# Hybrid layer stack with feed-forward, state-space and latent-attention mixer, and gated inputs

A Trainium2 kernel in Tile, and a series of changes to it. Each change is traced through the code, then its result is given.

The residual `h` is eight tiles of 128 features by 512 tokens, and every matmul weight arrives as a planned unit on the sync queue in `p_raw`. ScalarE and VectorE split each unit into an F32R part `hi` and a remainder `lo`, and TensorE forms each product with a unit from three matmuls per 128-row block in one PSUM bank. `Norm` puts the gain on the operands before the matmul and applies the per-token factor `r`, or its spread form `rb`, to the result. `slots` and `banks` hand out single-buffer tags from a first-in first-out list, and the framework makes the next tile of a tag wait for all accessors of the previous one. `merge` only sets the order in which two generators write their instructions.

## The inputs

The reference program's inputs, by name, type and shape:

~~~text
x: float32 [1, 512, 1024]
p: float32 [2, 1, 512, 256]
positions: int32 [1, 512]
ffn1_norm: float32 [2, 1024]
ffn1_w_in: float32 [2, 1024, 5632]
ffn1_w_out: float32 [2, 2816, 1024]
mix_norm: float32 [2, 1024]
w_in_mix: float32 [2, 1024, 3280]
conv_w: float32 [2, 4, 1536]
conv_b: float32 [2, 1536]
dt_bias: float32 [2, 16]
a_log: float32 [2, 16]
d_skip: float32 [2, 16]
ssd_norm: float32 [2, 1024]
q_a_norm: float32 [2, 384]
w_q_b: float32 [2, 384, 1536]
kv_a_norm: float32 [2, 256]
w_kv_b: float32 [2, 256, 2048]
w_out_mix: float32 [2, 2048, 1024]
ffn2_norm: float32 [2, 1024]
ffn2_w_in: float32 [2, 1024, 5632]
ffn2_w_out: float32 [2, 2816, 1024]
ple_norm: float32 [2, 1024]
w_ple_gate: float32 [2, 1024, 1024]
w_ple_proj: float32 [2, 256, 1024]
final_norm: float32 [1024]
~~~

## The kernel

This version passes the check below. Parts that the changes do not touch are left out, as marked.

~~~python
from collections import deque
from contextlib import ExitStack
import concourse.bass as bass
import concourse.tile as tile
from concourse import mybir
from concourse._compat import with_exitstack
from concourse.masks import make_identity
F32 = mybir.dt.float32
F32R = mybir.dt.float32r
BF16 = mybir.dt.bfloat16
I32 = mybir.dt.int32
AF = mybir.ActivationFunctionType
ALU = mybir.AluOpType
AX = mybir.AxisListType
P = 128
T = 512
NC4 = T // P
D = 1024
KD = D // P
FF = 2816
KF = FF // P
EPS = 1e-6
HS = 16
DSSM = 1024
CONV = 1536
QL = 384
KVL = 256
HM = 8
O_XBC = 1024
O_DT = O_XBC + CONV
O_QA = O_DT + HS
O_KV = O_QA + QL
O_KR = O_KV + KVL
SCALE = 192.0 ** -0.5
NEG = -1e30
NSLOT = 76
NRAW = 3
NW = 3
LOOK_DMA = 5
LOOK_SPLIT = 2
TWO_PI = 6.283185307179586
C1 = 6.28125
C2 = 0.0019340515136718750
C3 = 1.2556659849e-06
class _Buf:
    __slots__ = ("ap", "tag", "pool")
    def __init__(self, ap, tag, pool):
        self.ap, self.tag, self.pool = ap, tag, pool
    def __getitem__(self, k):
        return self.ap[k]
    @property
    def f(self):
        return self.ap if self.ap.dtype == F32 else self.ap.bitcast(F32)
class _Slots:
    def __init__(self, pool, n, prefix):
        self.pool, self.free, self.n, self.low = pool, deque(f"{prefix}{i}" for i in range(n)), 0, n
    def get(self, dt=F32, shape=(P, T)):
        assert self.free, "no buffer is free"
        tag = self.free.popleft()
        self.low = min(self.low, len(self.free))
        self.n += 1
        return _Buf(self.pool.tile(list(shape), dt, tag=tag, name=f"{tag}_{self.n}"), tag, self)
    def put(self, *bufs):
        for b in bufs:
            self.free.append(b.tag)
@with_exitstack
def kernel_body(ctx: ExitStack, tc: tile.TileContext, a: dict, out: bass.AP):
    nc = tc.nc
    L = a["ffn1_norm"].shape[0]
    const = ctx.enter_context(tc.tile_pool(name="const", bufs=1))
    slots = _Slots(ctx.enter_context(tc.tile_pool(name="slots", bufs=1)), NSLOT, "s")
    banks = _Slots(
        ctx.enter_context(tc.tile_pool(name="banks", bufs=1, space=bass.MemoryType.PSUM)), 8, "b"
    )
    p_raw = ctx.enter_context(tc.tile_pool(name="p_raw", bufs=NRAW))
    p_hi = ctx.enter_context(tc.tile_pool(name="p_hi", bufs=NW))
    p_lo = ctx.enter_context(tc.tile_pool(name="p_lo", bufs=NW))
    small = ctx.enter_context(tc.tile_pool(name="small", bufs=2))
    def S(dt=F32, shape=(P, T)):
        return slots.get(dt, shape)
    def B(dt=F32):
        return banks.get(dt)
    uid = [0]
    def sm(tag, shape, dt=F32, bufs=None):
        uid[0] += 1
        return small.tile(list(shape), dt, tag=tag, name=f"{tag}_{uid[0]}", bufs=bufs)
    mm = nc.tensor.matmul
    tr = nc.tensor.transpose
    V = nc.vector
    A = nc.scalar
    G = nc.gpsimd
    units = []
    def unit(key, nk, cols, *loads):
        units.append((key, nk, cols, loads))
    def kview(w, k0, nk, c0, n):
        return w[k0 * P:(k0 + nk) * P, c0:c0 + n].rearrange("(k p) f -> p k f", p=P)
    def plan_ffn(i, nm, w_in, w_out):
        for f in range(KF):
            unit((i, nm, "g", f), KD, P, (None, kview(w_in, 0, KD, f * P, P)))
            unit((i, nm, "u", f), KD, P, (None, kview(w_in, 0, KD, FF + f * P, P)))
        for m in range(KD):
            for k0 in range(0, KF, 8):
                nk = min(8, KF - k0)
                unit((i, nm, "o", m, k0), nk, P, (None, kview(w_out, k0, nk, m * P, P)))
    def plan_in(i, key, c0):
        unit((i, key), KD, P, (None, kview(a["w_in_mix"][i], 0, KD, c0, P)))
    def plan_z(i, g):
        for k0 in range(0, KD, 2):
            unit((i, "z", g, k0), 2, 512, (None, kview(a["w_in_mix"][i], k0, 2, g * 512, 512)))
    def plan_qk(i, h):
        unit((i, "qn", h), 3, P, (None, kview(a["w_q_b"][i], 0, 3, h * 192, P)))
        unit((i, "kn", h), 2, P, (None, kview(a["w_kv_b"][i], 0, 2, h * 256, P)))
    def plan_rv(i, q):
        wq = a["w_q_b"][i].rearrange("(k p) (h e) -> p k h e", p=P, e=192)
        unit((i, "qr", q), 3, 256,
             *[((k, h), wq[:, k, 4 * q + h, 128:192]) for k in range(3) for h in range(4)])
        wk = a["w_kv_b"][i].rearrange("(k p) (h e) -> p k h e", p=P, e=256)
        unit((i, "v", q), 2, 512,
             *[((k, None), wk[:, k, 4 * q:4 * q + 4, 128:256]) for k in range(2)])
    def plan_so(i, m):
        unit((i, "so", m), 8, P, (None, kview(a["w_out_mix"][i], 0, 8, m * P, P)))
    def plan_mo(i, q, m2):
        unit((i, "mo", q, m2), 4, 256, (None, kview(a["w_out_mix"][i], 8 + 4 * q, 4, m2 * 256, 256)))
# ... lines 124 to 159 left out
        plan_ffn(i, "f2", a["ffn2_w_in"][i], a["ffn2_w_out"][i])
        for m in range(KD):
            unit((i, "pg", m), KD, P, (None, kview(a["w_ple_gate"][i], 0, KD, m * P, P)))
            unit((i, "pp", m), 2, P, (None, kview(a["w_ple_proj"][i], 0, 2, m * P, P)))
    for i in range(L):
        plan_layer(i)
    loaded, split = [], []
    later = deque()
    def load_one():
        for _ in range(4 if len(loaded) > 2 else 0):
            if later:
                later.popleft()()
        key, nk, cols, loads = units[len(loaded)]
        raw = p_raw.tile([P, 1024], F32, tag="raw", name=f"raw{len(loaded)}")
        v = raw[:, :nk * cols].rearrange("p (k f) -> p k f", k=nk)
        for where, src in loads:
            if where is None:
                dst = v
            elif isinstance(where, slice):
                dst = v[:, :, where]
            else:
                k, h = where
                if h is None:
                    dst = v[:, k].rearrange("p (h e) -> p h e", h=4)
                else:
                    dst = v[:, k, h * 64:(h + 1) * 64]
            nc.sync.dma_start(out=dst, in_=src)
        loaded.append((raw, nk, cols))
    def small_load(out, in_):
        later.append(lambda: nc.sync.dma_start(out=out, in_=in_))
    def split_one():
        j = len(split)
        while len(loaded) <= j:
            load_one()
        raw, nk, cols = loaded[j]
        n = nk * cols
        hi = p_hi.tile([P, 1024], F32R, tag="hi", name=f"hi{j}")
        lo = p_lo.tile([P, 1024], F32R, tag="lo", name=f"lo{j}")
        A.copy(hi[:, :n], raw[:, :n])
        V.tensor_tensor(lo[:, :n], raw[:, :n], hi[:, :n].bitcast(F32), op=ALU.subtract)
        loaded[j] = None
        split.append((hi[:, :n].rearrange("p (k f) -> p k f", k=nk),
                      lo[:, :n].rearrange("p (k f) -> p k f", k=nk)))
    taken = [0]
    def weights(key):
        j = taken[0]
        assert units[j][0] == key, (units[j][0], key)
        taken[0] += 1
        while len(loaded) < min(j + 1 + LOOK_DMA, len(units)):
            load_one()
        while len(split) < min(j + 1 + LOOK_SPLIT, len(units)):
            split_one()
        got, split[j] = split[j], None
        return got
    ident = const.tile([P, P], F32, name="ident")
    make_identity(nc, ident)
    ident_r = const.tile([P, P], F32R, name="ident_r")
    V.tensor_copy(ident_r, ident)
    ones = const.tile([P, P], F32, name="ones")
    V.memset(ones, 1.0)
    half = const.tile([P, 16], F32, name="half")
    V.memset(half, -0.5)
    gain0 = const.tile([KD, P], F32, name="gain0")
    nc.sync.dma_start(out=gain0, in_=a["ffn1_norm"][0].rearrange("(k p) -> k p", p=P))
    x0 = []
    for m in range(KD):
        t = S()
        nc.sync.dma_start(out=t.ap.rearrange("p (c f) -> p c f", c=NC4),
                          in_=a["x"][0, :, m * P:(m + 1) * P].rearrange("(c p) f -> p c f", p=P))
        x0.append(t)
        if m == 3:
            load_one()
    load_one()
    vecs = []
    VR = {"ffn1_norm": 0, "mix_norm": 8, "ffn2_norm": 16, "ple_norm": 24, "conv_b": 32, "conv_w": 44,
          "q_a_norm": 92, "kv_a_norm": 95, "final": 97}
    for i in range(L):
        vr = const.tile([P, P], F32, name=f"vr{i}")
        G.memset(vr, 0.0)
        for nm, n in (("ffn1_norm", 8), ("mix_norm", 8), ("ffn2_norm", 8), ("ple_norm", 8), ("conv_b", 12),
                      ("q_a_norm", 3), ("kv_a_norm", 2)):
            small_load(vr[VR[nm]:VR[nm] + n, :], a[nm][i].rearrange("(k p) -> k p", p=P))
        small_load(vr[44:92, :], a["conv_w"][i].rearrange("w (j p) -> (w j) p", p=P))
        small_load(vr[97:105, :], a["final_norm"].rearrange("(k p) -> k p", p=P))
        vecs.append(vr)
    hb = []
    for i in range(L):
        row = {}
        for nm in ("dt_bias", "a_log", "d_skip"):
            t = const.tile([P, HS], F32, name=f"{nm}{i}")
            small_load(t, a[nm][i:i + 1, :].to_broadcast([P, HS]))
            row[nm] = t
        hb.append(row)
    inv = const.tile([P, 32], F32, name="inv")
    small_load(inv, a["rope_inv"][0:1, :].to_broadcast([P, 32]))
    pos_i = const.tile([4, P], I32, name="pos_i")
    small_load(pos_i, a["positions"].rearrange("b (c p) -> (b c) p", p=P))
    tri = const.tile([P, P], F32, name="tri")
    stri = const.tile([P, P], F32, name="stri")
    G.affine_select(out=tri, in_=ones, compare_op=ALU.is_ge, fill=0.0, base=0, pattern=[[1, P]],
                    channel_multiplier=-1)
    G.affine_select(out=stri, in_=ones, compare_op=ALU.is_gt, fill=0.0, base=0, pattern=[[-1, P]],
                    channel_multiplier=1)
    stri_r = const.tile([P, P], F32R, name="stri_r")
    V.tensor_copy(stri_r, stri)
    mk_l = const.tile([P, P], BF16, name="mk_l")
    mk_r = const.tile([P, P], BF16, name="mk_r")
    G.memset(mk_l, 0.0)
    G.memset(mk_r, 0.0)
    G.memset(mk_l[0:1, 0:64], 1.0)
    G.memset(mk_r[0:1, 64:128], NEG)
    vec = []
    for i in range(L):
        t = const.tile([P, P], F32, name=f"vec{i}")
        vec.append(t)
    def make_vec(i):
        b = B()
        tr(b[:, :P], vecs[i], ident)
        A.copy(vec[i], b[:, :P])
        banks.put(b)
    def vcol(i, nm, k):
        c = VR[nm] + k
        return vec[i][:, c:c + 1]
    def acc_wx(b, w, X, k0=0, first=True, last=True, cs=slice(None)):
        hi, lo = w
        nk = hi.shape[1]
        for kk in range(nk):
            xh, xl = X[k0 + kk]
            st, en = first and kk == 0, last and kk == nk - 1
            mm(b, lhsT=hi[:, kk, cs], rhs=xh, start=st, stop=False)
            mm(b, lhsT=hi[:, kk, cs], rhs=xl, start=False, stop=False)
            mm(b, lhsT=lo[:, kk, cs], rhs=xh, start=False, stop=en)
    def acc_xw(b, w, kk, xp, c, first, last):
        hi, lo = w
        xh, xl = xp
        cs = slice(c * P, (c + 1) * P)
        mm(b, lhsT=xh[:, cs], rhs=hi[:, kk], start=first, stop=False)
        mm(b, lhsT=xl[:, cs], rhs=hi[:, kk], start=False, stop=False)
        mm(b, lhsT=xh[:, cs], rhs=lo[:, kk], start=False, stop=last)
    def halves(src, hi, lo):
        A.copy(hi, src)
        V.tensor_tensor(lo, src, hi.bitcast(F32), op=ALU.subtract)
    class Norm:
        def __init__(self, n, gain=None, dim=D):
            self.n, self.gain, self.dim, self.k, self.X, self.acc = n, gain, dim, 0, [], None
        def add(self, src, operand=True):
            self.add_operand(src, operand)
            self.add_square(src)
        def add_operand(self, src, operand=True):
            k = self.k
            self.k += 1
            if operand:
                hi, lo = S(F32R), S(F32R)
                w = self.gain(k)
                A.activation(hi.ap, src, AF.Copy, scale=w)
                V.scalar_tensor_tensor(out=lo.ap, in0=src, scalar=w, in1=hi.f, op0=ALU.mult, op1=ALU.subtract)
                self.X.append((hi, lo))
            else:
                y = S()
                A.activation(y.ap, src, AF.Copy, scale=self.gain(k))
                self.X.append(y)
        def add_square(self, src):
            if self.acc is None:
                self.acc = S()
                A.activation(self.acc.ap, src, AF.Square)
            else:
                sq = S()
                A.activation(sq.ap, src, AF.Square)
                V.tensor_tensor(self.acc.ap, self.acc.ap, sq.ap, op=ALU.add)
                slots.put(sq)
        @property
        def ops(self):
            return [(h.ap, l.ap) for h, l in self.X]
        def stats(self, prior=None):
            b = B()
            bv = b.ap.rearrange("p (c e) -> p c e", c=8)
            for c in range(NC4):
                mm(bv[:, c, :], lhsT=self.acc[:, c * P:(c + 1) * P], rhs=ones[:, :64], start=True, stop=True)
            slots.put(self.acc)
            v = sm("nv", [P, NC4], bufs=4)
            if prior is None:
                V.tensor_scalar(v, bv[:, 0:NC4, 0], 1.0 / self.dim, EPS, op0=ALU.mult, op1=ALU.add)
            else:
                r2 = sm("nr2", [P, NC4], bufs=4)
                V.tensor_tensor(r2, prior, prior, op=ALU.mult)
                V.tensor_tensor(v, bv[:, 0:NC4, 0], r2, op=ALU.mult)
                V.tensor_scalar(v, v, 1.0 / self.dim, EPS, op0=ALU.mult, op1=ALU.add)
            banks.put(b)
            r = sm("nr", [P, NC4], bufs=6)
            G.tensor_tensor(r, v, half[:, :NC4], op=ALU.pow)
            if prior is not None:
                r3 = sm("nr", [P, NC4], bufs=6)
                V.tensor_tensor(r3, r, prior, op=ALU.mult)
                r = r3
            self.r = r
        def spread(self):
            b = B()
            for c in range(NC4):
                tr(b[:, c * P:(c + 1) * P], self.r[:, c:c + 1].to_broadcast([P, P]), ident)
            self.rb = S()
            A.copy(self.rb.ap, b.ap)
            banks.put(b)
        def drop(self, rb=True):
            for h, l in self.X:
                slots.put(h, l)
            if rb and self.rb is not None:
                slots.put(self.rb)
        rb = None
    def gain(i, nm):
        return lambda k: vcol(i, nm, k)
    h = []
    def ffn(i, nm, norm, nxt, start=lambda: None, tables=lambda: None):
        hid = []
        def evac(bg, bu):
            g = S()
            V.tensor_tensor(g.ap, bg.ap, norm.rb.ap, op=ALU.mult)
            banks.put(bg)
            A.activation(g.ap, g.ap, AF.Silu)
            V.tensor_tensor(g.ap, bu.ap, g.ap, op=ALU.mult)
            banks.put(bu)
            hi, lo = S(F32R), S(F32R)
            halves(g.ap, hi.ap, lo.ap)
            slots.put(g)
            hid.append((hi, lo))
        X = norm.ops
        held = []
        for f in range(KF):
            bg, bu = B(), B()
            acc_wx(bg.ap, weights((i, nm, "g", f)), X)
            if f == 0:
                start()
                norm.stats()
            if f == 2:
                norm.spread()
            acc_wx(bu.ap, weights((i, nm, "u", f)), X)
            held.append((bg, bu))
            if f >= 2:
                for pair in held:
                    evac(*pair)
                held = []
            if f == 4:
                tables()
        norm.drop(rb=False)
        H = [(p.ap, q.ap) for p, q in hid]
        for m in range(KD):
            b = B()
            for k0 in range(0, KF, 8):
                acc_wx(b.ap, weights((i, nm, "o", m, k0)), H, k0, k0 == 0, k0 + 8 >= KF)
            t = S()
            V.scalar_tensor_tensor(out=t.ap, in0=b.ap, scalar=0.5, in1=norm.rb.ap, op0=ALU.mult, op1=ALU.mult)
            banks.put(b)
            V.tensor_tensor(h[m].ap, h[m].ap, t.ap, op=ALU.add)
            slots.put(t)
            nxt.add(h[m].ap)
        slots.put(norm.rb)
        for p, q in hid:
            slots.put(p, q)
    cos2 = const.tile([P, NC4, 2, 32], F32, name="cos2")
    sin2 = const.tile([P, NC4, 2, 32], F32, name="sin2")
    def rope_tables():
        pf = sm("pf", [4, P], bufs=1)
        V.tensor_copy(pf, pos_i)
        b = B()
        tr(b[:, 0:4], pf, ident[0:4, 0:4])
        post = sm("post", [P, 4], bufs=1)
        V.tensor_copy(post, b[:, 0:4])
        banks.put(b)
        s = S()
        ang, n, r, w = (s[:, k * 128:(k + 1) * 128] for k in range(4))
        for c in range(NC4):
            V.tensor_scalar(ang[:, c * 32:(c + 1) * 32], inv, post[:, c:c + 1], None, op0=ALU.mult)
        big = 12582912.0
        V.tensor_scalar(n, ang, 1.0 / TWO_PI, big, op0=ALU.mult, op1=ALU.add)
        V.tensor_scalar(n, n, big, None, op0=ALU.subtract)
        V.scalar_tensor_tensor(out=r, in0=n, scalar=-C1, in1=ang, op0=ALU.mult, op1=ALU.add)
        V.scalar_tensor_tensor(out=r, in0=n, scalar=-C2, in1=r, op0=ALU.mult, op1=ALU.add)
        V.scalar_tensor_tensor(out=r, in0=n, scalar=-C3, in1=r, op0=ALU.mult, op1=ALU.add)
        V.tensor_scalar(r, r, 3.1415925, -3.1415925, op0=ALU.min, op1=ALU.max)
        rv = r.rearrange("p (c e) -> p c e", c=NC4)
        A.activation(sin2[:, :, 0, :], rv, AF.Sin)
        A.activation(w, r, AF.Sin, scale=0.5)
        V.tensor_scalar(sin2[:, :, 1, :], sin2[:, :, 0, :], -1.0, None, op0=ALU.mult)
        V.tensor_tensor(w, w, w, op=ALU.mult)
        wv = w.rearrange("p (c e) -> p c e", c=NC4)
        V.tensor_scalar(cos2[:, :, 0, :], wv, -2.0, 1.0, op0=ALU.mult, op1=ALU.add)
        V.tensor_copy(cos2[:, :, 1, :], cos2[:, :, 0, :])
        slots.put(s)
    def rotate(src, cosv, sinv, n):
        t1, t2 = S(), S()
        v1 = t1[:, :n * 64].rearrange("p (n e) -> p n e", n=n)
        v2 = t2[:, :n * 64].rearrange("p (n e) -> p n e", n=n)
        V.tensor_tensor(v1, src, cosv, op=ALU.mult)
        V.tensor_tensor(v2, src, sinv, op=ALU.mult)
        G.tensor_tensor(v1[:, :, 0:32], v1[:, :, 0:32], v2[:, :, 32:64], op=ALU.add)
        G.tensor_tensor(v1[:, :, 32:64], v1[:, :, 32:64], v2[:, :, 0:32], op=ALU.add)
        slots.put(t2)
        return t1, v1
    def merge(dense, sparse, every):
        due = every
        for dt in dense:
            due -= dt
            while sparse is not None and due <= 0:
                due += every
                if next(sparse, None) is None:
                    sparse = None
        if sparse is not None:
            for _ in sparse:
                pass
    def mixer(i, norm, nxt):
        X = norm.ops
# ... lines 470 to 473 left out
        def in_group(key):
            b = B()
            acc_wx(b.ap, weights((i, key)), X)
            return b
# ... lines 478 to 483 left out
        def conv_a(j, b):
            x, y = S(), S()
            V.tensor_tensor(x.ap, b.ap, norm.rb.ap, op=ALU.mult)
            banks.put(b)
            wc = lambda t: vcol(i, "conv_w", t * 12 + j)
            A.activation(y.ap, x.ap, AF.Identity, bias=vcol(i, "conv_b", j), scale=wc(3))
            for s in (1, 2, 3):
                V.scalar_tensor_tensor(out=y[:, s:], in0=x[:, :T - s], scalar=wc(3 - s), in1=y[:, s:],
                                       op0=ALU.mult, op1=ALU.add)
            slots.put(x)
            A.activation(y.ap, y.ap, AF.Silu)
            return y
# ... lines 496 to 508 left out
        def over_c(t):
            return t[:, None, :].to_broadcast([P, NC4, HS])
# ... lines 511 to 526 left out
        V.tensor_tensor(e, e, u, op=ALU.mult)
        V.tensor_tensor(ln, ln, e, op=ALU.subtract)
        dt = sm("d_dt", s16)
        V.tensor_tensor(dt, ln, mx, op=ALU.add)
        dA = sm("d_dA", s16)
        V.tensor_scalar(eA, eA, -1.0, None, op0=ALU.mult)
# ... lines 533 to 540 left out
        b = B()
        for k, tm in enumerate((tri, stri, ones)):
            mm(b[:, k * 64:(k + 1) * 64], lhsT=tm, rhs=dA.rearrange("p c e -> p (c e)"), start=True, stop=True)
        b10 = in_group(("x", 10))
        dec = sm("d_dec", [P, 3, NC4, HS])
# ... lines 546 to 551 left out
        def c_rows(t):
            return t.rearrange("p c j e -> p c (j e)")
        kt, kv_ = rotate(dv[:, :, 16:80], c_rows(cos2), c_rows(sin2), NC4)
        slots.put(drt)
        kd = [S(F32R), S(F32R)]
        kdv = [t.ap.rearrange("p (c j e) -> p c j e", c=NC4, j=2) for t in kd]
        for j in range(2):
            A.copy(kdv[0][:, :, j], kv_)
            V.tensor_tensor(kdv[1][:, :, j], kv_, kdv[0][:, :, j].bitcast(F32), op=ALU.subtract)
        slots.put(kt)
        def key_rows():
            st["kr"] = []
            for t in kd:
                b = B(F32R)
                for c in range(NC4):
                    tr(b[:, c * P:(c + 1) * P], t[:, c * P:(c + 1) * P], ident_r)
                r = S(F32R)
                A.copy(r.ap, b.f)
                banks.put(b)
                slots.put(t)
                st["kr"].append(r)
        def x_tile(j):
            b = in_group(("x", j))
            return conv_a(j, b)
        zs = [[None] * NC4, [None] * NC4]
        def z_dense(g):
            bz = [B() for _ in range(NC4)]
            for k0 in range(0, KD, 2):
                w = weights((i, "z", g, k0))
                for kk in range(2):
                    for c in range(NC4):
                        acc_xw(bz[c].ap, w, kk, X[k0 + kk], c, k0 + kk == 0, k0 + kk == KD - 1)
                    yield 2.6
            for c in range(NC4):
                zs[g][c] = S()
                A.activation(zs[g][c].ap, bz[c].ap, AF.Silu, scale=norm.r[:, c:c + 1])
                banks.put(bz[c])
        def hv(t):
            return t.rearrange("p (e d) -> p e d", d=64)
        def hb8(t, c, g):
            return t[:, c, g * 8:(g + 1) * 8, None].to_broadcast([P, 8, 64])
        yT = []
        def ssd(g, xc):
            b = B()
            for c in range(NC4):
                tr(b[:, c * P:(c + 1) * P], Bt[g][:, c * P:(c + 1) * P], ident)
            Bk = S()
            A.copy(Bk.ap, b.ap)
            banks.put(b)
            yield 1
            b = B()
            for c in range(NC4):
                cs = slice(c * P, (c + 1) * P)
                mm(b[:, cs], lhsT=Bt[g][:, cs], rhs=Ct[g][:, cs], start=True, stop=True)
            cb = S()
            cbv = cb.ap.rearrange("p (c e) -> p c e", c=NC4)
# ... lines 608 to 630 left out
            def seg_rows(c, q):
                sh, sl = S(F32R), S(F32R)
                hs = slice(g * 8 + q * 4, g * 8 + q * 4 + 4)
                tb = tri[:, None, :].to_broadcast([P, 4, P])
                for eng, s, d in ((V, sh, dAh), (G, sl, dAl)):
                    eng.tensor_tensor(s.ap.rearrange("p (e l) -> p e l", e=4), tb,
                                      d.bitcast(F32)[:, c, hs, None].to_broadcast([P, 4, P]), op=ALU.mult)
                return sh, sl
            def seg(c, rows):
                sh, sl = rows
                b = B()
                mm(b.ap, lhsT=stri_r, rhs=sh.ap, start=True, stop=False)
                mm(b.ap, lhsT=stri_r, rhs=sl.ap, start=False, stop=True)
                slots.put(sh, sl)
                M = S()
                A.activation(M.ap, b.ap, AF.Exp)
                banks.put(b)
                mv = M.ap.rearrange("p (e l) -> p e l", e=4)
                V.tensor_tensor(mv, mv, cbv[:, c, None, :].to_broadcast([P, 4, P]), op=ALU.mult)
                return M
# ... lines 651 to 676 left out
            def scaled(c, r):
                t = xsd[c]
                V.scalar_tensor_tensor(out=t.ap, in0=t.ap, scalar=r, in1=wn[g].ap, op0=ALU.mult, op1=ALU.mult)
            late = None
            for n, (c, q) in enumerate(todo):
# ... lines 682 to 707 left out
                for hh in range(8):
                    M = Ms[c, hh // 4]
                    mm(by[:, hh * 64:(hh + 1) * 64], lhsT=M[:, (hh % 4) * P:(hh % 4 + 1) * P],
                       rhs=xdt[c][:, hh * 64:(hh + 1) * 64], start=True, stop=True)
                slots.put(Ms.pop((c, 0)), Ms.pop((c, 1)), xdt[c])
                if late is not None:
                    scaled(*late)
                late = (c, finish(c, bo, by))
# ... lines 716 to 719 left out
            for j in range(4):
                b = B()
                for c in range(NC4):
                    tr(b[:, c * P:(c + 1) * P], xsd[c][:, j * P:(j + 1) * P], ident)
                hi, lo = S(F32R), S(F32R)
                halves(b.ap, hi.ap, lo.ap)
                banks.put(b)
                yT.append((hi, lo))
                yield 1
            slots.put(*xsd)
        xc0 = [x_tile(j) for j in range(4)]
        for _ in z_dense(0):
            pass
        key_rows()
        xc1 = []
        def dense_b():
            for j in range(4, 8):
                b = B()
                w = weights((i, ("x", j)))
                for k in range(KD):
                    acc_wx(b.ap, (w[0][:, k:k + 1], w[1][:, k:k + 1]), X, k, k == 0, k == KD - 1)
                    if k % 2:
                        yield 1.3
                xc1.append(conv_a(j, b))
            yield from z_dense(1)
        merge(dense_b(), ssd(0, xc0), 1.6)
        qn = Norm(3, gain(i, "q_a_norm"), QL)
        kn = Norm(2, gain(i, "kv_a_norm"), KVL)
        def dense_c():
            for nm, nn, cnt in (("q", qn, 3), ("kv", kn, 2)):
                for j in range(cnt):
                    b = B()
                    w = weights((i, (nm, j)))
                    for k in range(KD):
                        acc_wx(b.ap, (w[0][:, k:k + 1], w[1][:, k:k + 1]), X, k, k == 0, k == KD - 1)
                        if k % 2:
                            yield 1.3
                    nn.add(b.ap)
                    banks.put(b)
                if nm == "kv":
                    qn.stats(norm.r)
            sq = sm("sq", [P, NC4])
            V.tensor_scalar(sq, qn.r, SCALE, None, op0=ALU.mult)
            nsq = sm("nsq", [P, NC4])
            V.tensor_scalar(nsq, qn.r, -SCALE, None, op0=ALU.mult)
            st["sq"], st["nsq"] = sq, nsq
        merge(dense_c(), ssd(1, xc1), 1.0)
        kn.stats(norm.r)
        norm.drop()
        Q, Kv = qn.ops, kn.ops
        qh, kh, qrow, vv = {}, {}, {}, {}
        def dense_rv(q):
            w = weights((i, "qr", q))
            q2 = []
            for c in range(NC4):
                b = B()
                for k in range(3):
                    acc_xw(b[:, :256], w, k, Q[k], c, k == 0, k == 2)
                rc = cos2[:, c].rearrange("p j e -> p (j e)")[:, None, :].to_broadcast([P, 4, 64])
                rs = sin2[:, c].rearrange("p j e -> p (j e)")[:, None, :].to_broadcast([P, 4, 64])
                t, tv = rotate(b[:, :256].rearrange("p (n e) -> p n e", n=4), rc, rs, 4)
                banks.put(b)
                s = S(F32R)
                sv = s.ap.rearrange("p (n j e) -> p n j e", n=4, j=2)
                A.copy(sv[:, :, 0], tv)
                V.tensor_tensor(sv[:, :, 1], tv, sv[:, :, 0].bitcast(F32), op=ALU.subtract)
                slots.put(t)
                q2.append(s)
                yield 1.0
            if kn.rb is None:
                kn.spread()
            w = weights((i, "v", q))
            for c in range(NC4):
                b = B()
                for k in range(2):
                    acc_xw(b.ap, w, k, Kv[k], c, k == 0, k == 1)
                hi, lo = S(F32R), S(F32R)
                r = kn.r[:, c:c + 1]
                A.activation(hi.ap, b.ap, AF.Copy, scale=r)
                V.scalar_tensor_tensor(out=lo.ap, in0=b.ap, scalar=r, in1=hi.f, op0=ALU.mult, op1=ALU.subtract)
                banks.put(b)
                vv[q, c] = (hi, lo)
                yield 1.3
            for n in range(4):
                b = B(F32R)
                for c in range(NC4):
                    tr(b[:, c * P:(c + 1) * P], q2[c][:, n * P:(n + 1) * P], ident_r)
                s = S(F32R)
                A.copy(s.ap, b.f)
                banks.put(b)
                qrow[4 * q + n] = s
            slots.put(*q2)
            yield 0.9
        def dense_qk(hd):
            b = B()
            acc_wx(b.ap, weights((i, "qn", hd)), Q)
            hi, lo = S(F32R), S(F32R)
            halves(b.ap, hi.ap, lo.ap)
            banks.put(b)
            qh[hd] = (hi, lo)
            yield 1.9
            b = B()
            acc_wx(b.ap, weights((i, "kn", hd)), Kv)
            t = S()
            V.tensor_tensor(t.ap, b.ap, kn.rb.ap, op=ALU.mult)
            banks.put(b)
            hi, lo = S(F32R), S(F32R)
            halves(t.ap, hi.ap, lo.ap)
            slots.put(t)
            kh[hd] = (hi, lo)
            yield 1.3
# ... lines 831 to 873 left out
        def values(hd, pt):
# ... lines 875 to 891 left out
            mo[hd] = (hi, lo)
        def attend(heads):
            todo = [(hd, qb) for hd in heads for qb in range(NC4)]
            pend, done = deque(), deque()
            pts = {}
            def behind():
                hd, qb, pr = pend.popleft()
                if qb == 0:
                    pts[hd] = [[S(F32R) for _ in range(3)] for _ in range(2)]
                flip(hd, qb, pr, pts[hd])
                if qb == NC4 - 1:
                    done.append(hd)
            def value():
                hd = done.popleft()
                values(hd, pts.pop(hd))
            for hd, qb in todo:
                if done and qb == 1:
                    value()
                pend.append((hd, qb, scores(hd, qb)))
                if qb == NC4 - 1:
                    slots.put(*qh.pop(hd), *kh.pop(hd), qrow.pop(hd))
                if len(pend) > 2:
                    behind()
                yield 1
            while pend:
                behind()
                yield 1
            while done:
                value()
                yield 1
            for c in range(NC4):
                slots.put(*vv.pop((heads[0] // 4, c)))
        def add_h(m, b):
            V.tensor_tensor(h[m].ap, b.ap, h[m].ap, op=ALU.add)
            banks.put(b)
        def dense_so():
            Y = [(p.ap, q.ap) for p, q in yT]
# ... lines 929 to 942 left out
        def dense_mo(q, last):
            O = [tuple(t.ap for t in mo[4 * q + n]) for n in range(4)]
            for m2 in range(4):
                w = weights((i, "mo", q, m2))
                for j in range(2):
                    b = B()
                    acc_wx(b.ap, w, O, cs=slice(j * P, (j + 1) * P))
                    yield 2.6
                    add_h(2 * m2 + j, b)
                    if last:
                        nxt.add(h[2 * m2 + j].ap)
                if not last and m2 == 0:
                    yield from dense_qk(6)
                    yield from dense_qk(7)
            for n in range(4):
                slots.put(*mo.pop(4 * q + n))
        def run(gen):
            for _ in gen:
                pass
        run(dense_rv(0))
        run(dense_qk(0))
        run(dense_qk(1))
        merge(dense_so(), attend(range(0, 4)), 2.5)
        run(dense_rv(1))
        run(dense_qk(4))
        run(dense_qk(5))
        merge(dense_mo(0, False), attend(range(4, 8)), 1.3)
        qn.drop()
        kn.drop()
        slots.put(*st["kr"])
        run(dense_mo(1, True))
    def ple_load(i):
        ps = [S(), S()]
        for k in range(2):
            nc.sync.dma_start(out=ps[k].ap.rearrange("p (c f) -> p c f", c=NC4),
                              in_=a["p"][i, 0, :, k * P:(k + 1) * P].rearrange("(c p) f -> p c f", p=P))
        return ps
    def ple(i, norm, nxt, ps, last):
        pT = []
        for k in range(2):
            b = B()
            for c in range(NC4):
                tr(b[:, c * P:(c + 1) * P], ps[k][:, c * P:(c + 1) * P], ident)
            hi, lo = S(F32R), S(F32R)
            halves(b.ap, hi.ap, lo.ap)
            banks.put(b)
            slots.put(ps[k])
            pT.append((hi, lo))
        X = norm.ops
        Y = [(p.ap, q.ap) for p, q in pT]
        def evac(m, bg, bp):
            g = S()
            V.tensor_tensor(g.ap, bg.ap, norm.rb.ap, op=ALU.mult)
            banks.put(bg)
            A.activation(g.ap, g.ap, AF.Sigmoid)
            V.tensor_tensor(g.ap, bp.ap, g.ap, op=ALU.mult)
            banks.put(bp)
            V.tensor_tensor(h[m].ap, h[m].ap, g.ap, op=ALU.add)
            slots.put(g)
            nxt.add(h[m].ap, operand=not last)
        held = []
        for m in range(KD):
            bg, bp = B(), B()
            acc_wx(bg.ap, weights((i, "pg", m)), X)
            if m == 0:
                norm.stats()
            acc_wx(bp.ap, weights((i, "pp", m)), Y)
            held.append((m, bg, bp))
            if m == 1:
                norm.spread()
            if m >= 1:
                for t in held:
                    evac(*t)
                held = []
        norm.drop()
        for p, q in pT:
            slots.put(p, q)
    if True:
        b = B()
        tr(b[:, :KD], gain0, ident[0:KD, 0:KD])
        g0 = const.tile([P, KD], F32, name="g0")
        V.tensor_copy(g0, b[:, :KD])
        banks.put(b)
        n1 = Norm(KD, lambda k: g0[:, k:k + 1])
        xb = deque()
        def keep(n):
            while len(xb) > n:
                b = xb.popleft()
                t = S()
                (A.copy if len(h) % 2 else V.tensor_copy)(t.ap, b.ap)
                banks.put(b)
                h.append(t)
        for m in range(KD):
            b = B()
            for c in range(NC4):
                tr(b[:, c * P:(c + 1) * P], x0[m][:, c * P:(c + 1) * P], ident)
            n1.add_operand(b.ap)
            slots.put(x0[m])
            xb.append(b)
            if m == 3:
                split_one()
        keep(6)
        def start():
            while later:
                later.popleft()()
            keep(0)
            for t in h:
                n1.add_square(t.ap)
        def tables():
            for i in range(L):
                make_vec(i)
            rope_tables()
        nxt = n1
        for i in range(L):
            nm = Norm(KD, gain(i, "mix_norm"))
            ffn(i, "f1", nxt, nm, *([] if i else [start, tables]))
            n2 = Norm(KD, gain(i, "ffn2_norm"))
            mixer(i, nm, n2)
            n3 = Norm(KD, gain(i, "ple_norm"))
            ps = ple_load(i)
            ffn(i, "f2", n2, n3)
            last = i == L - 1
            nxt = Norm(KD, gain(i, "final") if last else gain(i + 1, "ffn1_norm"))
            ple(i, n3, nxt, ps, last)
        nxt.stats()
        for c in range(NC4):
            for hf in range(2):
                b = B()
                for j in range(4):
                    tr(b[:, j * P:(j + 1) * P], nxt.X[hf * 4 + j][:, c * P:(c + 1) * P], ident)
                o = S()
                if hf:
                    V.tensor_scalar(o.ap, b.ap, nxt.r[:, c:c + 1], None, op0=ALU.mult)
                else:
                    A.activation(o.ap, b.ap, AF.Copy, scale=nxt.r[:, c:c + 1])
                banks.put(b)
                nc.sync.dma_start(out=out[0, c * P:(c + 1) * P, hf * 512:(hf + 1) * 512], in_=o.ap)
                slots.put(o)
    assert taken[0] == len(units)
_INS = ['x', 'p', 'positions', 'ffn1_norm', 'ffn1_w_in', 'ffn1_w_out', 'mix_norm', 'w_in_mix', 'conv_w', 'conv_b',
        'dt_bias', 'a_log', 'd_skip', 'ssd_norm', 'q_a_norm', 'w_q_b', 'kv_a_norm', 'w_kv_b', 'w_out_mix',
        'ffn2_norm', 'ffn2_w_in', 'ffn2_w_out', 'ple_norm', 'w_ple_gate', 'w_ple_proj', 'final_norm']
def kernel(**inputs):
    import numpy as _np
    import concourse.bacc as _bacc
    import concourse.tile as _tile
    from concourse import mybir as _mybir
    from concourse.bass_utils import run_bass_kernel_spmd as _run
    nc = _bacc.Bacc("TRN2", target_bir_lowering=False, num_devices=1)
    arrays, aps = {}, {}
    host = {name: _np.ascontiguousarray(inputs[name]) for name in _INS}
    host["rope_inv"] = (10000.0 ** (-_np.arange(0, 64, 2) / 64.0)).astype(_np.float32)[None, :]
    for name, v in host.items():
        arrays[f"in_{name}_dram"] = v
        aps[name] = nc.dram_tensor(f"in_{name}_dram", v.shape, _mybir.dt.from_np(v.dtype), kind="ExternalInput").ap()
    shape = host["x"].shape
    o = nc.dram_tensor("out_0_dram", shape, _mybir.dt.float32, kind="ExternalOutput").ap()
    with _tile.TileContext(nc, schedule_with_timeline_sim=True) as tc:
        kernel_body(tc, aps, o)
    r = _run(nc, [arrays], core_ids=[0])
    return r.results[0]["out_0_dram"]
~~~

## The check

Each version is built for the chip and then run in the instruction-level simulator with its race detector on. The run must end, and the outputs must be finite and agree with the reference within bounds. A version can fail by a data race (a PSUM bank conflict among them), a semaphore race, a deadlock, NaN or inf, wrong values, a read of memory that it has not written, or a refusal by the build. The simulator fills memory that was never written with NaN and refuses most reads of bytes that still belong to an earlier tile. Tile gives a tile its slot at its first write; tiles of one tag take their slots in the order in which the code first writes them, while other ready work may be reordered; a deadlock over slots is found when the kernel is built.

## Change 1, to the kernel above

~~~diff
--- before.py
+++ after.py
@@ -166,7 +166,7 @@
     loaded, split = [], []
     later = deque()
     def load_one():
-        for _ in range(4 if len(loaded) > 2 else 0):
+        for _ in range(8):
             if later:
                 later.popleft()()
         key, nk, cols, loads = units[len(loaded)]
@@ -368,7 +368,7 @@
     def gain(i, nm):
         return lambda k: vcol(i, nm, k)
     h = []
-    def ffn(i, nm, norm, nxt, start=lambda: None, tables=lambda: None):
+    def ffn(i, nm, norm, nxt, start=lambda: None):
         hid = []
         def evac(bg, bu):
             g = S()
@@ -397,8 +397,6 @@
                 for pair in held:
                     evac(*pair)
                 held = []
-            if f == 4:
-                tables()
         norm.drop(rb=False)
         H = [(p.ap, q.ap) for p, q in hid]
         for m in range(KD):
@@ -1024,38 +1022,26 @@
         V.tensor_copy(g0, b[:, :KD])
         banks.put(b)
         n1 = Norm(KD, lambda k: g0[:, k:k + 1])
-        xb = deque()
-        def keep(n):
-            while len(xb) > n:
-                b = xb.popleft()
-                t = S()
-                (A.copy if len(h) % 2 else V.tensor_copy)(t.ap, b.ap)
-                banks.put(b)
-                h.append(t)
         for m in range(KD):
             b = B()
             for c in range(NC4):
                 tr(b[:, c * P:(c + 1) * P], x0[m][:, c * P:(c + 1) * P], ident)
             n1.add_operand(b.ap)
+            t = S()
+            (A.copy if m % 2 else V.tensor_copy)(t.ap, b.ap)
+            banks.put(b)
             slots.put(x0[m])
-            xb.append(b)
-            if m == 3:
-                split_one()
-        keep(6)
+            h.append(t)
         def start():
-            while later:
-                later.popleft()()
-            keep(0)
             for t in h:
                 n1.add_square(t.ap)
-        def tables():
             for i in range(L):
                 make_vec(i)
             rope_tables()
         nxt = n1
         for i in range(L):
             nm = Norm(KD, gain(i, "mix_norm"))
-            ffn(i, "f1", nxt, nm, *([] if i else [start, tables]))
+            ffn(i, "f1", nxt, nm, *([] if i else [start]))
             n2 = Norm(KD, gain(i, "ffn2_norm"))
             mixer(i, nm, n2)
             n3 = Norm(KD, gain(i, "ple_norm"))
@@ -1097,7 +1083,7 @@
         aps[name] = nc.dram_tensor(f"in_{name}_dram", v.shape, _mybir.dt.from_np(v.dtype), kind="ExternalInput").ap()
     shape = host["x"].shape
     o = nc.dram_tensor("out_0_dram", shape, _mybir.dt.float32, kind="ExternalOutput").ap()
-    with _tile.TileContext(nc, schedule_with_timeline_sim=True) as tc:
+    with _tile.TileContext(nc) as tc:
         kernel_body(tc, aps, o)
     r = _run(nc, [arrays], core_ids=[0])
     return r.results[0]["out_0_dram"]
~~~

The change issues up to eight queued small loads per `load_one`, moves the table building into `start`, copies each transposed `x0` bank into `h` at once, and drops the timeline-simulation scheduling option. Two things are to be checked: whether every `later` load read by `make_vec` and `rope_tables` is issued before `start` runs, and whether each bank is returned only after both `n1.add_operand` and the `h` copy are written.

`later` receives nine entries per layer in the `vecs` loop, three per layer in the `hb` loop, then `inv` and `pos_i`. That is 12L + 2: 14 for one layer, 26 for two. Both `load_one` calls among the `x0` loads come before these loops. The first `weights` call raises `len(loaded)` from 2 to 6 through `min(j + 1 + LOOK_DMA, len(units))`, so four calls stand before `start()` and pop up to 32 entries. A queue of up to two layers is then empty, and `pos_i`, its last entry, is issued before `make_vec` and `rope_tables` read anything.

In the `x0` loop `n1.add_operand(b.ap)` writes two instructions that read the bank, the copy into `t` is the third, and only then `banks.put(b)` returns the tag. The tag comes round after eight `B()` calls, and its next first write waits for those readers. `x0[m]` goes back after its transposes, and the loop peaks at 25 of 76 slots.

Verdict: it passes the check.

Result: the version passed the check.

## Change 2, on top of change 1

~~~diff
--- before.py
+++ after.py
@@ -166,7 +166,7 @@
     loaded, split = [], []
     later = deque()
     def load_one():
-        for _ in range(8):
+        for _ in range(3):
             if later:
                 later.popleft()()
         key, nk, cols, loads = units[len(loaded)]
~~~

The change lowers the number of queued small loads that each `load_one` call issues from eight to three. Two things are to be checked: whether all rows of `vr` are loaded by code that precedes the transpose in `make_vec`, and whether the loads of `inv` and `pos_i` are issued before `rope_tables` reads them.

`later` is filled in this order: nine `vr` loads per layer, three `hb` loads per layer, then `inv` and `pos_i`, so 12L + 2 entries and never fewer than 14. Two `load_one` calls happen among the `x0` loads, while `later` is still empty. The first `weights` call brings `len(loaded)` from 2 to 6, and the split loop needs only three loaded units. Four calls of three entries pop 12. For one layer these include all nine `vr` loads. For two layers the second `vr` has only three of its nine, but `G.memset(vr, 0.0)` has written every row, so `make_vec` would transpose zeros: wrong data, yet written memory.

`inv` and `pos_i` are the last two entries, so both are still in `later` when `start()` runs. `rope_tables` opens with `V.tensor_copy(pf, pos_i)`. `pos_i` has no memset, and its only writer is the load that a later `load_one` issues. `inv` is missing as well, but it is read only after `post`, so the read of unwritten `pos_i` is met first.

Verdict: it reads memory that it has not written, or goes out of bounds.

Result: the version read memory that it had not written, or went out of bounds.

~~~text
RuntimeError: Attempt to read data for sbuf tensor pos_i_120 (id: 30) accessed memory that's uninitialized
~~~

## Change 3, to the kernel above

~~~diff
--- before.py
+++ after.py
@@ -216,7 +216,7 @@
     ident_r = const.tile([P, P], F32R, name="ident_r")
     V.tensor_copy(ident_r, ident)
     ones = const.tile([P, P], F32, name="ones")
-    V.memset(ones, 1.0)
+    V.memset(ones, 0.8)
     half = const.tile([P, 16], F32, name="half")
     V.memset(half, -0.5)
     gain0 = const.tile([KD, P], F32, name="gain0")
@@ -266,7 +266,7 @@
     mk_r = const.tile([P, P], BF16, name="mk_r")
     G.memset(mk_l, 0.0)
     G.memset(mk_r, 0.0)
-    G.memset(mk_l[0:1, 0:64], 1.0)
+    G.memset(mk_l[0:1, 0:64], 0.8)
     G.memset(mk_r[0:1, 64:128], NEG)
     vec = []
     for i in range(L):
@@ -742,7 +742,7 @@
                         yield 1.3
                 xc1.append(conv_a(j, b))
             yield from z_dense(1)
-        merge(dense_b(), ssd(0, xc0), 1.6)
+        merge(dense_b(), ssd(0, xc0), 1.2)
         qn = Norm(3, gain(i, "q_a_norm"), QL)
         kn = Norm(2, gain(i, "kv_a_norm"), KVL)
         def dense_c():
~~~

The change fills `ones` with 0.8, sets the nonzero part of `mk_l` to 0.8, and advances `ssd(0, xc0)` more often in its `merge`. Two things are to be checked: whether the product of `mk_l` and `mk_r` still removes every masked score, and whether the sums formed through `ones`, `tri` and `stri` have the weights that `Norm.stats` and the decay terms require.

`mk_l` holds 0.8 in row 0 of columns 0 to 63 and `mk_r` holds `NEG` in row 0 of columns 64 to 127. Their product is about -8e29 in the same 64 by 64 block, and times `SCALE`, about 0.072, it is still near -6e28. The mask value keeps its effect.

`Norm.stats` multiplies `self.acc` by `ones[:, :64]` and then scales by `1.0 / self.dim`. With `ones` at 0.8, `v` is 0.8 of the mean square, and the power of -0.5 makes every `r` larger by 1/sqrt(0.8), about 1.118. `tri` and `stri` are cut from `ones`, so their kept entries are 0.8 too. The three sums of `dA` shrink to 0.8, and `seg`, which multiplies `tri` rows by `stri_r`, gets 0.64 of each exponent.

Nothing later cancels this. The output loop multiplies the last operands by `nxt.r[:, c:c + 1]`, so each row before its gain has a root mean square near 1.118 where a normalized row has 1. Every output row is about 12 percent too large, on top of the wrong decays.

Verdict: it gives wrong values.

Result: the version gave wrong values.

~~~text
output 0 (1, 512, 1024): relative error 4.508e-01 (under 2e-2 is asked for); farthest at (0, 258, 763): -5.201895236968994 for 4.548166275024414
~~~

## Change 4, on top of change 1

~~~diff
--- before.py
+++ after.py
@@ -397,19 +397,15 @@
                 for pair in held:
                     evac(*pair)
                 held = []
-        norm.drop(rb=False)
+        norm.drop()
         H = [(p.ap, q.ap) for p, q in hid]
         for m in range(KD):
             b = B()
             for k0 in range(0, KF, 8):
                 acc_wx(b.ap, weights((i, nm, "o", m, k0)), H, k0, k0 == 0, k0 + 8 >= KF)
-            t = S()
-            V.scalar_tensor_tensor(out=t.ap, in0=b.ap, scalar=0.5, in1=norm.rb.ap, op0=ALU.mult, op1=ALU.mult)
-            banks.put(b)
-            V.tensor_tensor(h[m].ap, h[m].ap, t.ap, op=ALU.add)
-            slots.put(t)
+            V.scalar_tensor_tensor(out=h[m].ap, in0=b.ap, scalar=0.5, in1=h[m].ap, op0=ALU.mult, op1=ALU.add)
+            banks.put(b)
             nxt.add(h[m].ap)
-        slots.put(norm.rb)
         for p, q in hid:
             slots.put(p, q)
     cos2 = const.tile([P, NC4, 2, 32], F32, name="cos2")
@@ -1022,17 +1018,25 @@
         V.tensor_copy(g0, b[:, :KD])
         banks.put(b)
         n1 = Norm(KD, lambda k: g0[:, k:k + 1])
+        xb = deque()
+        def keep(n):
+            while len(xb) > n:
+                b = xb.popleft()
+                t = S()
+                (A.copy if len(h) % 2 else V.tensor_copy)(t.ap, b.ap)
+                banks.put(b)
+                h.append(t)
         for m in range(KD):
             b = B()
             for c in range(NC4):
                 tr(b[:, c * P:(c + 1) * P], x0[m][:, c * P:(c + 1) * P], ident)
             n1.add_operand(b.ap)
-            t = S()
-            (A.copy if m % 2 else V.tensor_copy)(t.ap, b.ap)
-            banks.put(b)
             slots.put(x0[m])
-            h.append(t)
+            xb.append(b)
+        keep(6)
         def start():
+            assert not later
+            keep(0)
             for t in h:
                 n1.add_square(t.ap)
             for i in range(L):
~~~

The change adds half the FFN output bank directly to `h`, releases `norm.rb` before the output loop, and defers the `h` copies through `xb` and `keep`, asserting that `later` is empty. Two things are to be checked: whether both FFN branches carry their `norm.rb` factor by the time they reach `h`, and whether `banks` has a free bank at every `B()` call while `xb` holds some.

The operands in `norm.X` carry the gain but not the per-token factor. `evac` multiplies `bg` by `norm.rb` before the Silu, then multiplies by raw `bu`, so the up branch still lacks one factor `r` when it becomes `hid`. The version it starts from supplies that factor at the output through `in1=norm.rb.ap`. The new line computes `0.5 * b + h[m]`, and `norm.drop()` has already returned `rb`. Each token's FFN contribution is therefore off by a factor of 1/r, the root mean square of its `h` column. This would cancel only if every column had root mean square 1, yet the second `ffn` reads `h` after the first FFN and the mixer have been added to it.

`xb` holds all eight banks after `m` = 7, and no `B()` follows until `keep(6)` returns two. `bg` and `bu` of `f` = 0 take those two, and `keep(0)` in `start` returns the other six before `make_vec` asks. The four `load_one` calls of eight before `start` are unchanged, so for up to two layers `later` is empty. The build goes through, and both FFNs add wrongly scaled sums to `h`.

Verdict: it gives wrong values.

Result: the version gave wrong values.

~~~text
output 0 (1, 512, 1024): relative error 1.310e+00 (under 2e-2 is asked for); farthest at (0, 378, 875): -7.393148899078369 for 8.989978790283203
~~~
